# A change to a kernel

A Trainium2 kernel in Tile for eight cores. Each change is traced through the code before it is run; then its result is given, and at the end why.

## The inputs

From the reference program:

~~~python
D_MODEL = 1024
BATCH = 1
SEQ = 256
DEPTH = 2
N_A_LAYERS = DEPTH // 2
N_B_LAYERS = DEPTH - N_A_LAYERS
DN_ALPHA = (2 * DEPTH) ** 0.25
DN_BETA = (8 * DEPTH) ** -0.25
LN_EPS = 1e-5
RMS_EPS = 1e-6
NEG_INF = -1e30
Q_BLOCK = 128
NSA_HEADS = 16
NSA_KV_GROUPS = 4
NSA_GROUP_SIZE = NSA_HEADS // NSA_KV_GROUPS
NSA_HEAD_DIM = D_MODEL // NSA_HEADS
CMP_LEN = 32
CMP_STRIDE = 16
CMP_HIDDEN = 2 * NSA_HEAD_DIM
SEL_BLOCK = 64
SEL_TOPN = 16
FORCE_BONUS = 1e4
WINDOW = 512
NSA_Q_COLS = NSA_HEADS * NSA_HEAD_DIM
NSA_KV_COLS = NSA_KV_GROUPS * NSA_HEAD_DIM
NSA_IN_COLS = NSA_Q_COLS + 6 * NSA_KV_COLS + 3 * NSA_HEADS
MLA_HEADS = 16
MLA_NOPE = 64
MLA_ROPE = 32
MLA_V = 64
MLA_Q_LORA = 768
MLA_KV_LORA = 256
ROPE_THETA = 10000.0
PEER_HEADS = 8
PEER_NKEYS = 128
PEER_EXPERTS = PEER_NKEYS * PEER_NKEYS
PEER_QDIM = 256
PEER_HALF = PEER_QDIM // 2
PEER_TOPK = 16
PEER_CHUNK = 128
kernel_name = "yoco_nsa_mla_peer_deepnorm"
~~~

The reference program's inputs, by name, type and shape, before any split over the cores:

~~~text
x: bfloat16 [1, 256, 1024]
nsa_w_in: bfloat16 [1, 1024, 2608]
nsa_cmp_k_w1: bfloat16 [1, 2048, 128]
nsa_cmp_k_w2: bfloat16 [1, 128, 64]
nsa_cmp_k_pe: bfloat16 [1, 32, 64]
nsa_cmp_v_w1: bfloat16 [1, 2048, 128]
nsa_cmp_v_w2: bfloat16 [1, 128, 64]
nsa_cmp_v_pe: bfloat16 [1, 32, 64]
nsa_w_out: bfloat16 [1, 1024, 1024]
nsa_ln_g: bfloat16 [1, 1024]
nsa_ln_b: bfloat16 [1, 1024]
mla_w_dkv: bfloat16 [1024, 256]
mla_kv_norm_g: bfloat16 [256]
mla_w_kr: bfloat16 [1024, 32]
mla_w_uk: bfloat16 [256, 16, 64]
mla_w_uv: bfloat16 [256, 16, 64]
mla_w_dq: bfloat16 [1, 1024, 768]
mla_q_norm_g: bfloat16 [1, 768]
mla_w_uq: bfloat16 [1, 768, 16, 96]
mla_w_out: bfloat16 [1, 1024, 1024]
mla_ln_g: bfloat16 [1, 1024]
mla_ln_b: bfloat16 [1, 1024]
peer_w_q: bfloat16 [2, 1024, 2048]
peer_subkeys: bfloat16 [2, 8, 2, 128, 128]
peer_u: bfloat16 [2, 16384, 1024]
peer_v: bfloat16 [2, 16384, 1024]
peer_ln_g: bfloat16 [2, 1024]
peer_ln_b: bfloat16 [2, 1024]
~~~

## The kernel

This version passes the check below. Parts that the changes do not touch are left out, as marked.

~~~python
import numpy as np
import ml_dtypes
import concourse.bass as bass
from concourse import mybir
from concourse.kernels.custom_comms import mesh
AF = mybir.ActivationFunctionType
ALU = mybir.AluOpType
AX = mybir.AxisListType
BF = mybir.dt.bfloat16
F32 = mybir.dt.float32
I32 = mybir.dt.int32
U32 = mybir.dt.uint32
GRP = [list(range(8))]
NPBF = ml_dtypes.bfloat16
ALPHA = 4.0 ** 0.25
# ... lines 16 to 26 left out
def _tables():
# ... lines 28 to 44 left out
    st = np.concatenate([-s, s], 0).astype(np.float32)
    sc = np.float32(96.0 ** -0.5)
# ... lines 47 to 50 left out
def kernel(tc, ins, outs):
# ... lines 52 to 56 left out
    K = kp.__enter__()
    pp = tc.psum_pool(name="pp", bufs=1)
    PS = pp.__enter__()
    def bank(shape, dt=F32, tag="mm", bufs=6, name=None):
        return PS.tile(shape, dt, tag=tag, bufs=bufs, name=name or tag, padded_shape=None)
    def const(key, shape, dt, ap=None, eng=None):
# ... lines 63 to 68 stand in the diff
    nc.sync.dma_start(out=xn[:], in_=ins["x"][0].rearrange("(u p) d -> p u d", p=128))
    ident = const("ident", [128, 128], BF, eng=nc.scalar)
    w_in = ins["nsa_w_in"][0]
    pen = N.tile([32, 2, 64], BF, name="pen")
    nc.scalar.dma_start(out=pen[:, 0], in_=ins["nsa_cmp_k_pe"][0])
    nc.scalar.dma_start(out=pen[:, 1], in_=ins["nsa_cmp_v_pe"][0])
    wkv = N.tile([128, 8, 6, 64], BF, name="wkv")
# ... lines 76 to 78 left out
    wq = N.tile([128, 8, 128], BF, name="wq")
    nc.sync.dma_start(out=wq[:], in_=w_in[:, bass.ds(pid * 128, 128)].rearrange("(c q) x -> q c x", q=128))
    w1 = N.tile([128, 32, 128], BF, name="w1")
    for b in range(2):
        for a, nm in ((0, "nsa_cmp_k_w1"), (64, "nsa_cmp_v_w1")):
            nc.sync.dma_start(out=w1[a:a + 64, 16 * b:16 * b + 16], in_=ins[nm][0].rearrange("(l d) h -> d l h", d=64)[:, 16 * b:16 * b + 16])
    w2 = N.tile([128, 2, 64], BF, name="w2")
    nc.sync.dma_start(out=w2[:, 0], in_=ins["nsa_cmp_k_w2"][0])
# ... lines 87 to 99 stand in the diff
    kcm = N.tile([65, 15], F32, name="kcm")
    for h in range(2):
        nc.gpsimd.dma_start(out=qa[h][64:65, :], in_=tabs["qaug"][bass.ds(pid, 1), :, h, :].rearrange("o r t -> (o r) t"))
    nc.gpsimd.dma_start(out=ksT[64:65, :], in_=tabs["kaug"][:])
    nc.gpsimd.dma_start(out=kwT[64:65, :], in_=tabs["kaug"][:])
    nc.gpsimd.dma_start(out=kcm[64:65, :], in_=tabs["caug"][:])
    dmask = const("dmask", [128, 128], BF, eng=nc.gpsimd)
    cmask = const("cmask", [128, 2, 15], BF, eng=nc.gpsimd)
    cvalid = const("cvalid", [128, 2], F32, eng=nc.gpsimd)
    ropeq = const("ropeq", [128, 256], F32, eng=nc.gpsimd)
# ... lines 110 to 118 stand in the diff
    dve.memset(epsl[:], 1e-5)
    epsr = K.tile([128, 1], F32, name="epsr")
    dve.memset(epsr[:], 1e-6)
    iot7 = K.tile([128, 128], I32, name="iot7")
    pool.iota(iot7[:], [[1, 128]], base=0, channel_multiplier=0)
    iot8 = K.tile([128, 256], I32, name="iot8")
# ... lines 125 to 140 stand in the diff
        nc.sync.dma_start(out=w[:], in_=ins["peer_w_q"][l].rearrange("(c q) x -> q c x", q=128))
# ... lines 142 to 155 stand in the diff
        for c in range(2):
            pe.transpose(p[:, c, :], kn[:, c, :], ident[:])
        dve.tensor_copy(kt[:], p[:])
        return kt
    class U:
# ... lines 161 to 169 stand in the diff
            for _ in range(min(n, 16 - self.i)):
                i = self.i
                self.i += 1
                p = bank([128, 8, 128], BF, tag="tr", bufs=2)
                for c in range(8):
                    pe.transpose(p[:, c, :], self.un[i // 2][:, i % 2, c * 128:(c + 1) * 128], ident[:])
                if (i % 2 if engs is None else engs == "a"):
                    act.copy(self.ut[:, :, i * 128:(i + 1) * 128], p[:])
                else:
                    dve.tensor_copy(self.ut[:, :, i * 128:(i + 1) * 128], p[:])
# ... lines 180 to 208 stand in the diff
        for c in range(4):
            for u in range(2):
                pe.transpose(p[:, c, u * 128:(u + 1) * 128], xn[:, u, (4 * b + c) * 128:(4 * b + c + 1) * 128], ident[:])
        (act.copy if b else dve.tensor_copy)(xT[:, 4 * b:4 * b + 4, :], p[:])
    hres = K.tile([128, 8, 32], F32, tag="hres", name="hres", bufs=2)
    for u in range(2):
        dve.tensor_copy(hres[:, :, u * 16:(u + 1) * 16], xT[:, :, bass.ds(pid * 16 + u * 128, 16)])
    p = bank([128, 32], BF, tag="tr", bufs=2)
    pe.transpose(p[:], pen[:].rearrange("l a d -> l (a d)"), ident[0:32, 0:32])
# ... lines 218 to 235 left out
    for m, dst in ((2, ksT), (4, kwT)):
# ... lines 237 to 263 left out
    def softmax(pl, s, nmx, Z, tagp):
        P = pl.tile([128, 384], F32, tag=tagp, name=tagp, bufs=2)
        for u, (lo, hi) in enumerate(((0, 128), (128, 384))):
            dve.reduce_max(nmx[u], s[:, lo:hi], axis=AX.X, negate=True)
            act.activation(P[:, lo:hi], s[:, lo:hi], AF.Exp, bias=nmx[u], accum_out=Z[u])
        return P
    def transp(pl, P, tagp, dt):
        pt = bank([128, 384])
        for lo in (0, 128, 256):
            pe.transpose(pt[:, lo:lo + 128], P[:, lo:lo + 128], identf[:])
        sb = pl.tile([128, 384], dt, tag=tagp, name=tagp, bufs=2)
        act.copy(sb[:, 0:192], pt[:, 0:192])
        dve.tensor_copy(sb[:, 192:384], pt[:, 192:384])
        return sb
    nmx = N.tile([128, 2, 3, 2], F32, name="nmx")
    Z = N.tile([128, 2, 3, 2], F32, name="Z")
    gz = N.tile([128, 2, 3, 2], F32, name="gz")
    oT = N.tile([128, 256], F32, name="oT")
    Pb = [[softmax(N, scores(qa[h], kT), [nmx[:, h, br, u:u + 1] for u in range(2)], [Z[:, h, br, u:u + 1] for u in range(2)], f"P{br}")
           for br, kT in ((1, ksT), (2, kwT))] for h in range(2)]
    hT = N.tile([128, 2, 2, 15], BF, name="hTc")
    hf = N.tile([128, 2, 15], F32, name="hfc")
    for a in range(2):
# ... lines 287 to 302 left out
        dve.tensor_tensor(out=hf[:, a, :], in0=hx, in1=hz, op=ALU.mult)
        dve.tensor_copy(hT[:, a, 0, :], hf[:, a, :])
        dve.tensor_tensor(out=hT[:, a, 1, :], in0=hf[:, a, :], in1=hT[:, a, 0, :], op=ALU.subtract)
    pk = bank([64, 15])
    for j in range(2):
        pe.matmul(pk[:], lhsT=w2[:, 0, :], rhs=hT[:, 0, j, :], start=j == 0, stop=j == 1)
    dve.tensor_copy(kcm[0:64, :], pk[:])
    pk = bank([15, 64])
    for j in range(2):
# ... lines 312 to 320 stand in the diff
        for u in range(2):
            pe.matmul(sc[:, u, :], lhsT=ident[:], rhs=cmask[:, u, :], start=True, stop=False)
            pe.matmul(sc[:, u, :], lhsT=qa[h][:, u * 128:(u + 1) * 128], rhs=kcm[:], start=False, stop=True)
        for u in range(2):
            dve.reduce_max(nmx[:, h, 0, u:u + 1], sc[:, u, :], axis=AX.X, negate=True)
            act.activation(Pc[:, u, :], sc[:, u, :], AF.Exp, bias=nmx[:, h, 0, u:u + 1], accum_out=Z[:, h, 0, u:u + 1])
        dve.reciprocal(gz[:, h], Z[:, h])
        dve.tensor_tensor(out=gz[:, h], in0=gz[:, h], in1=gate[:].rearrange("p u (h b) -> p h b u", h=2)[:, h], op=ALU.mult)
        dve.tensor_tensor(out=gz[:, h, 0, :], in0=gz[:, h, 0, :], in1=cvalid[:], op=ALU.mult)
# ... lines 330 to 333 left out
        po = bank([64, 256])
        Ts = [transp(N, Pb[h][i], f"PT{i}", F32) for i in range(2)]
        pc = bank([15, 256])
        for u in range(2):
            pe.transpose(pc[:, u * 128:(u + 1) * 128], Pc[:, u, :], identf[:])
        PcT = N.tile([15, 256], F32, tag="PcT", name="PcT", bufs=2)
        act.copy(PcT[:], pc[:])
        for i in range(2):
            pe.matmul(po[:], lhsT=vsw[:, 0, i, :], rhs=Ts[i][:, 0:256], start=i == 0, stop=False)
# ... lines 343 to 349 stand in the diff
            tc, r[:], oT[:].rearrange("q (u s p) -> q u s p", u=2, s=8),
            rearrange="R q u S p -> S q R u p", replica_groups=GRP)
        return r
# ... lines 353 to 365 stand in the diff
        dve.tensor_single_scalar(t.bitcast(I32), v.bitcast(I32), 1, op=ALU.logical_shift_right)
        dve.tensor_scalar(y.bitcast(I32), t.bitcast(I32), -1, 0x5F3759DF, op0=ALU.mult, op1=ALU.add)
        for _ in range(3):
# ... lines 369 to 418 stand in the diff
        ut = uu.ut
        qT = Q.tile([128, 2, 2, 128], F32, name="qT")
        pq = bank([128, 2, 256])
        for j in range(2):
            for a in range(2):
                for c in range(8):
                    pe.matmul(pq[:, a, :], lhsT=pw[:, c, a * 128:(a + 1) * 128], rhs=hT[j][:, :, c, :], start=j + c + a == 0, stop=j * c == 7 and a == 1)
# ... lines 426 to 432 stand in the diff
            for k in range(2):
                i = 2 * i2 + k
                for c in range(8):
                    pe.matmul(ph[:, k, :], lhsT=ut[:, c, i * 128:(i + 1) * 128], rhs=hT[0][:, :, c, :], start=c == 0, stop=c == 7)
            act.activation(Hg[:, 2 * i2:2 * i2 + 2, :], ph[:], AF.Gelu_apprx_tanh)
        hmat(0)
        sp = []
        for u in range(2):
            s_ = bank([128, 2, 128])
# ... lines 442 to 445 left out
        def topk(u):
            s_ = sp[u]
            vals = Q.tile([128, 2, 16], F32, tag="vals", name="vals", bufs=2)
            ki = Q.tile([128, 2, 16], U32, tag="ki", name="ki", bufs=2)
            sc = Q.tile([128, 2, 128], F32, tag="sc", name="sc", bufs=2)
            cand = Q.tile([128, 256], F32, tag="cand", name="cand", bufs=2)
            top = Q.tile([128, 16], F32, tag="top", name="top", bufs=2)
            pi = Q.tile([128, 16], U32, tag="pi", name="pi", bufs=2)
# ... lines 454 to 481 stand in the diff
                dve.max_index(pi[:, 8:16], top[:, 8:16], cand[:])
            rt = Q.tile([128, 3, 16], BF, tag="rt", name="rt", bufs=2)
            zs = Q.tile([128, 1], F32, tag="zs", name="zs", bufs=2)
            eg = Q.tile([128, 16], F32, tag="eg", name="eg", bufs=2)
            act.activation(eg[:], top[:], AF.Exp, bias=ng[:], accum_out=zs[:])
            return ki, top, pi, rt, zs, eg
        def lookup(u, st):
            ki, top, pi, rt, zs, eg = st
            pos = pi[:].bitcast(I32) if exact else top[:].bitcast(I32)
            kb = Q.tile([128, 2, 16], BF, tag="kb", name="kb", bufs=2)
# ... lines 492 to 498 left out
            for a in range(2):
                dve.tensor_tensor(out=eq[:, a], in0=iots[:], in1=abf[:, a].unsqueeze(1).to_broadcast([128, 16, 16]), op=ALU.is_equal)
            dve.tensor_tensor(out=eq[:], in0=eq[:], in1=kb[:].unsqueeze(3).to_broadcast([128, 2, 16, 16]), op=ALU.mult)
            dve.reciprocal(zs[:], zs[:])
            dve.tensor_scalar_mul(rt[:, 2, :], eg[:], zs[:])
            with nc.allow_low_precision(reason="indices below 128 are exact"):
                w = 8
                while w > 1:
# ... lines 507 to 513 stand in the diff
            px = bank([128, 3, 16])
            for a in range(3):
# ... lines 516 to 549 stand in the diff
                pds[u] = bank([128, 4, 8, 16])
            pd = pds[u]
            for il in range(16):
                pe.matmul(pd[:, dc % 4].rearrange("q s t -> q (s t)"), lhsT=v[:, il, dc * 128:(dc + 1) * 128],
                          rhs=Wt[u][:, il].rearrange("j r t -> j (r t)"), start=il == 0, stop=il == 15)
            if dc % 2:
                c0 = dc % 4 - 1
                dst = os_[u][:, dc // 4].rearrange("q s (d t) -> q d s t", d=4)[:, c0:c0 + 2]
                (act.copy if dc % 4 == 1 else dve.tensor_copy)(dst, pd[:, c0:c0 + 2])
        def rsend(u, half):
            a2a(orr[u][:, half], os_[u][:, half], "R q S x -> S q R x")
        pfs = {}
        def rsum(u, half):
            if half == 0:
                pfs[u] = bank([128, 8, 16])
            pf = pfs[u]
            for r in range(8):
                pe.matmul(pf[:, half * 4:half * 4 + 4, :], lhsT=ident[:], rhs=orr[u][:, half, r, :].rearrange("q (d t) -> q d t", d=4), start=r == 0, stop=r == 7)
        hmat(1)
        st0 = topk(0)
        hmat(2)
        rr0 = lookup(0, st0)
# ... lines 572 to 588 stand in the diff
            if dc % 2 == 1:
                gmat(1, AB1, dc // 2)
            if dc == 7:
# ... lines 592 to 642 stand in the diff
            pe.matmul(pcq[:, m], lhsT=wd[:, c, m * 128:(m + 1) * 128], rhs=hb[:, :, c, :], start=c == 0, stop=c == 7)
    pkr = bank([96, 2, 2, 32])
    for a in range(2):
        for c in range(8):
            pe.matmul(pkr[64:96, a], lhsT=wkr[:, c, a, :], rhs=hb[:, :, c, :], start=c == 0, stop=c == 7)
    cn = M.tile([128, 8, 32], F32, name="cn")
    c2 = M.tile([128, 8, 32], F32, name="c2")
    act.copy(c2[:], pcq[:, :, 1, :])
# ... lines 651 to 660 stand in the diff
    rt_ = M.tile([128, 2, 2, 32], F32, name="rmsn")
    rsqrt(rt_[:, 0], rs[:], rt_[:, 1])
    rs = rt_[:, 0]
    act.activation(warm[:], epsr[:], AF.Exp)
    dve.tensor_tensor(out=cn[:, 0:6], in0=cn[:, 0:6], in1=qng.unsqueeze(2).to_broadcast([128, 6, 32]), op=ALU.mult)
# ... lines 666 to 672 stand in the diff
    dve.tensor_tensor(out=kr1[64:96, 0:2], in0=pkr[64:96, :, 0, :], in1=kr2[64:96], op=ALU.add)
    dve.tensor_tensor(out=kr1[64:96, 0:2], in0=kr1[64:96, 0:2], in1=ropek[64:96], op=ALU.mult)
    dve.tensor_tensor(out=kr1[64:96, 2], in0=kr1[64:96, 0], in1=kr1[64:96, 1], op=ALU.add)
    dve.tensor_copy(cg[64:96, 0, 8, :], kr1[64:96, 2])
# ... lines 677 to 688 stand in the diff
    pqr = bank([128, 256])
    pkk = bank([128, 256])
    for j in range(2):
        for m in range(6):
            pe.matmul(pqr[:], lhsT=wur[:, m].rearrange("q a x -> q (a x)"), rhs=nat(m, j), start=m + j == 0, stop=m * 2 + j == 11)
        if j == 0:
            for m in range(6):
                pe.matmul(pqn[:], lhsT=wun[:, m].rearrange("q a x -> q (a x)"), rhs=nat(m, j), start=m == 0, stop=False)
# ... lines 697 to 707 left out
    for h in range(2):
        dve.tensor_tensor(out=Qh[64:96, h], in0=q1[32 * h:32 * h + 32], in1=q2[32 * h:32 * h + 32], op=ALU.add)
        act.mul(Qh[0:64, h], pqn[64 * h:64 * h + 64], 96.0 ** -0.5)
        act.copy(Kh[0:64, h], pkk[64 * h:64 * h + 64])
        dve.tensor_tensor(
            out=Kh[64:96, h].rearrange("q (u r p) -> q r u p", u=2, r=8),
            in0=cr[0][64:96, :, 8, :].rearrange("q r (u p) -> q r u p", u=2),
            in1=cr[1][64:96, :, 8, :].rearrange("q r (u p) -> q r u p", u=2), op=ALU.add)
# ... lines 716 to 722 stand in the diff
            pe.matmul(pv[:, u, :], lhsT=ckn[:, m, u * 128:(u + 1) * 128], rhs=wuv[:, m].rearrange("q h x -> q (h x)"), start=m == 0, stop=m == 1)
    act.copy(vm[:], pv[:])
    nmx = M.tile([128, 2, 2], F32, name="mnmx")
    Z = M.tile([128, 2, 2], F32, name="mZ")
    oT = M.tile([128, 256], F32, name="moT")
    Ps = [softmax(M, scores(Qh[:, h], Kh[:, h]), [nmx[:, h, u:u + 1] for u in range(2)], [Z[:, h, u:u + 1] for u in range(2)], "mP") for h in range(2)]
    u1.blocks(2)
    for h in range(2):
# ... lines 731 to 735 left out
        if h == 0:
            u1.blocks(1)
        po = bank([64, 256])
        lo, hi = 64 * h, 64 * h + 64
        pe.matmul(po[:], lhsT=vm[:, 0, lo:hi], rhs=T[:, 0:256], start=True, stop=False)
        pe.matmul(po[:, 128:256], lhsT=vm[:, 1, lo:hi], rhs=T[:, 256:384], start=False, stop=True)
        act.copy(oT[64 * h:64 * h + 64, :], po[:])
    act.activation(warm[:], epsr[:], AF.Gelu_apprx_tanh)
# ... lines 744 to 757 stand in the diff
    dst = outs[0][0].rearrange("(u r p) d -> u p r d", u=2, r=8)
    for u in range(2):
        pt = bank([16, 8, 128], BF, tag="tr", bufs=2)
        for c in range(8):
            pe.transpose(pt[:, c, :], hb[:, 0, c, u * 16:(u + 1) * 16], ident[:])
        ot = O.tile([16, 1024], BF, name=f"ot{u}")
        (act.copy if u == 0 else dve.tensor_copy)(ot[:], pt[:].rearrange("t c d -> t (c d)"))
# ... lines 765 to 771 left out
~~~

## The check

Each version is built for the chip and then run in the instruction-level simulator with its race detector on. The run must end, and the outputs must be finite and agree with the reference within bounds. A version can fail by a data race, a semaphore race, a deadlock, NaN or inf, wrong values, a read of memory that it has not written, or a refusal by the build. The simulator fills memory that was never written with NaN and refuses most reads of bytes that still belong to an earlier tile. Tile gives a tile its slot at its first write; tiles of one tag take their slots in the order in which the code first writes them, while other ready work may be reordered; a deadlock over slots is found when the kernel is built.

## Change 1, to the kernel above

~~~diff
--- before.py
+++ after.py
@@ -63,6 +63,9 @@
         x = K.tile(shape, dt, name="c_" + key)
         (eng or nc.sync).dma_start(out=x[:], in_=ap if ap is not None else tabs[key][:])
         return x
+    def gated(insts, after):
+        for i in insts:
+            tc.add_manual_dep(i.ins, after.ins.name, mybir.DependencyInfo(mybir.DependencyClass.Sync, mybir.DependencyReason.DATA), reason="keep bulk loads out of the exchanges")
     np_ = tc.sbuf_pool(name="nsa", bufs=1)
     N = np_.__enter__()
     xn = N.tile([128, 2, 1024], BF, name="xn")
@@ -87,13 +90,6 @@
     nc.sync.dma_start(out=w2[:, 1], in_=ins["nsa_cmp_v_w2"][0])
     wg = N.tile([128, 8, 6], BF, name="wg")
     nc.sync.dma_start(out=wg[:], in_=w_in[:, bass.ds(pid * 6 + 2560, 6)].rearrange("(c q) x -> q c x", q=128))
-    vr = N.tile([72, 128], BF, name="vr")
-    vecs = [("nsa_ln_g", 0, 8), ("nsa_ln_b", 0, 8), ("peer_ln_g", 0, 8), ("peer_ln_b", 0, 8), ("mla_ln_g", 0, 8),
-            ("mla_ln_b", 0, 8), ("peer_ln_g", 1, 8), ("peer_ln_b", 1, 8), ("mla_q_norm_g", 0, 6), ("mla_kv_norm_g", None, 2)]
-    for k, (nm, l, n) in enumerate(vecs):
-        ap = ins[nm] if l is None else ins[nm][l]
-        r0 = 8 * k if n != 2 else 70
-        nc.gpsimd.dma_start(out=vr[r0:r0 + n], in_=ap.rearrange("(c p) -> c p", p=128))
     qa = [N.tile([65, 256], F32, name=f"qa{h}") for h in range(2)]
     ksT = N.tile([65, 256], F32, name="ksT")
     kwT = N.tile([65, 256], F32, name="kwT")
@@ -110,9 +106,23 @@
     identf = const("identf", [128, 128], F32, eng=nc.gpsimd)
     ropek = K.tile([96, 2, 32], F32, name="ropek")
     nc.gpsimd.dma_start(out=ropek[64:96], in_=tabs["ropek"][bass.ds(pid, 1)].rearrange("o r a t -> (o r) a t"))
+    vr = K.tile([72, 128], BF, name="vr")
+    vecs = [("nsa_ln_g", 0, 8), ("nsa_ln_b", 0, 8), ("peer_ln_g", 0, 8), ("peer_ln_b", 0, 8), ("mla_ln_g", 0, 8),
+            ("mla_ln_b", 0, 8), ("peer_ln_g", 1, 8), ("peer_ln_b", 1, 8), ("mla_q_norm_g", 0, 6), ("mla_kv_norm_g", None, 2)]
+    for k, (nm, l, n) in enumerate(vecs):
+        ap = ins[nm] if l is None else ins[nm][l]
+        r0 = 8 * k if n != 2 else 70
+        nc.gpsimd.dma_start(out=vr[r0:r0 + n], in_=ap.rearrange("(c p) -> c p", p=128))
     vecT = K.tile([128, 72], F32, name="vecT")
     lng = {k: (vecT[:, 16 * i:16 * i + 8], vecT[:, 16 * i + 8:16 * i + 16]) for i, k in enumerate(("nsa", "p0", "mla", "p1"))}
     qng, kng = vecT[:, 64:70], vecT[:, 70:72]
+    wz = K.tile([128, 256], BF, name="wz")
+    dve.memset(wz[:], 0.0)
+    def warmup(n):
+        p = bank([128, 256], F32, tag="tr", bufs=2)
+        for _ in range(n):
+            pe.matmul(p[:], lhsT=wz[:, 0:128], rhs=wz[:], start=True, stop=True)
+    warmup(16)
     ones = K.tile([128, 128], F32, name="ones")
     dve.memset(ones[:], 1.0 / 1024)
     epsl = K.tile([128, 1], F32, name="epsl")
@@ -125,16 +135,22 @@
     pool.iota(iot8[:], [[1, 256]], base=0, channel_multiplier=0)
     iots = K.tile([128, 16, 16], BF, name="iots")
     pool.iota(iots[:], [[1, 16], [0, 16]], base=0, channel_multiplier=0, allow_small_or_imprecise_dtypes=True)
-    iotn = K.tile([128, 128], BF, name="iotn")
-    pool.iota(iotn[:], [[1, 128]], base=0, channel_multiplier=0, allow_small_or_imprecise_dtypes=True)
+    iotm = K.tile([128, 128, 8], BF, name="iotm")
+    pool.iota(iotm[:], [[1, 128], [0, 8]], base=0, channel_multiplier=0, allow_small_or_imprecise_dtypes=True)
+    hTs = [K.tile([128, 8, 8, 32], BF, name=f"hT{j}") for j in range(2)]
+    rgs = [K.tile([128, 2304], BF, name=f"rg{j}") for j in range(2)]
+    orrs = [K.tile([128, 2, 8, 64], BF, name=f"or{j}") for j in range(2)]
+    rrs = [K.tile([16, 3, 8, 16], BF, name=f"rr{j}") for j in range(2)]
     warm = K.tile([128, 1], F32, name="warm")
     act.activation(warm[:], epsr[:], AF.Exp)
     wp = tc.sbuf_pool(name="wp", bufs=1, side="right")
     W = wp.__enter__()
+    def load_wout_part(w, ap, i):
+        return nc.sync.dma_start(out=w[:, 2 * i:2 * i + 2], in_=ap.rearrange("(c q) d -> q c d", q=128)[:, 2 * i:2 * i + 2])
     def load_wout(ap):
         w = W.tile([128, 8, 1024], BF, tag="wout", name="wout", bufs=2)
-        for i in range(2):
-            nc.sync.dma_start(out=w[:, 4 * i:4 * i + 4], in_=ap.rearrange("(c q) d -> q c d", q=128)[:, 4 * i:4 * i + 4])
+        for i in range(4):
+            load_wout_part(w, ap, i)
         return w
     def load_peer_small(l):
         w = W.tile([128, 8, 256], BF, tag="pwq", name="pwq", bufs=1)
@@ -142,14 +158,12 @@
         kn = W.tile([128, 2, 128], BF, tag="kn", name="kn", bufs=2)
         nc.sync.dma_start(out=kn[:], in_=ins["peer_subkeys"][l, 0].rearrange("c k d -> k c d"))
         return w, kn
-    def load_u(l, b):
-        t = W.tile([128, 2, 1024], BF, tag="un", name="un", bufs=2)
-        nc.sync.dma_start(out=t[:], in_=ins["peer_u"][l].rearrange("(i j) d -> j i d", j=128)[:, 2 * b:2 * b + 2])
-        return t
+    def load_u(t, l, b):
+        return nc.sync.dma_start(out=t, in_=ins["peer_u"][l].rearrange("(i j) d -> j i d", j=128)[:, 2 * b:2 * b + 2])
     def new_v():
         return W.tile([128, 16, 1024], BF, tag="v", name="v", bufs=1)
     def load_v(v, l, b):
-        nc.sync.dma_start(out=v[:, 2 * b:2 * b + 2], in_=ins["peer_v"][l].rearrange("(i j) d -> j i d", j=128)[:, 2 * b:2 * b + 2])
+        return nc.sync.dma_start(out=v[:, 2 * b:2 * b + 2], in_=ins["peer_v"][l].rearrange("(i j) d -> j i d", j=128)[:, 2 * b:2 * b + 2])
     def prep_keys(kn):
         kt = W.tile([128, 2, 128], F32, tag="kt", name="kt", bufs=2)
         p = bank([128, 2, 128], BF, tag="tr", bufs=2)
@@ -161,9 +175,13 @@
         def __init__(self, l):
             self.l, self.i = l, 0
             self.un = []
-        def load(self, n):
+        def load(self, pl, n, bufs):
+            r = []
             for _ in range(n):
-                self.un.append(load_u(self.l, len(self.un)))
+                t = pl.tile([128, 2, 1024], BF, tag="un", name="un", bufs=bufs)
+                r.append(load_u(t[:], self.l, len(self.un)))
+                self.un.append(t)
+            return r
         def start(self):
             self.ut = W.tile([128, 8, 2048], BF, tag="ut", name="ut", bufs=1)
         def blocks(self, n, engs=None):
@@ -180,29 +198,37 @@
     u0, u1 = U(0), U(1)
     pw0, kn0 = load_peer_small(0)
     v0 = new_v()
-    u0.load(2)
+    u0.load(N, 4, 4)
     wout_a = load_wout(ins["nsa_w_out"][0])
-    for b in range(6):
-        u0.load(1)
-        load_v(v0, 0, b)
-    load_v(v0, 0, 6)
-    load_v(v0, 0, 7)
+    u0.load(N, 4, 4)
+    load_v(v0, 0, 0)
     wd = W.tile([128, 8, 1024], BF, tag="wout", name="wd", bufs=2)
-    nc.sync.dma_start(out=wd[:, :, 0:768], in_=ins["mla_w_dq"][0].rearrange("(c q) x -> q c x", q=128))
-    nc.sync.dma_start(out=wd[:, :, 768:1024], in_=ins["mla_w_dkv"].rearrange("(c q) x -> q c x", q=128))
     wkr = W.tile([128, 8, 2, 32], BF, name="wkr")
-    krs = ins["mla_w_kr"].rearrange("(c q) x -> q c x", q=128)
-    nc.sync.dma_start(out=wkr[:, :, 0, :], in_=krs)
     wun = W.tile([128, 6, 2, 64], BF, name="wun")
     wur = W.tile([128, 6, 4, 32], BF, name="wur")
-    uq = ins["mla_w_uq"][0].rearrange("(c q) h x -> q c h x", q=128)
-    for h in range(2):
-        nc.sync.dma_start(out=wun[:, :, h], in_=uq[:, :, h, 0:64])
-        nc.sync.dma_start(out=wur[:, :, h], in_=uq[:, :, h, 64:96])
     wuk = W.tile([128, 2, 2, 64], BF, name="wuk")
-    nc.sync.dma_start(out=wuk[:], in_=ins["mla_w_uk"].rearrange("(c q) h x -> q c h x", q=128))
     wuv = W.tile([128, 2, 2, 64], BF, name="wuv")
-    nc.sync.dma_start(out=wuv[:], in_=ins["mla_w_uv"].rearrange("(c q) h x -> q c h x", q=128))
+    def load_mla(part):
+        r = []
+        def ld(dst, src):
+            r.append(nc.sync.dma_start(out=dst, in_=src))
+        dq = ins["mla_w_dq"][0].rearrange("(c q) x -> q c x", q=128)
+        if part < 3:
+            ld(wd[:, :, 256 * part:256 * part + 256], dq[:, :, 256 * part:256 * part + 256])
+        else:
+            ld(wd[:, :, 768:1024], ins["mla_w_dkv"].rearrange("(c q) x -> q c x", q=128))
+            ld(wkr[:, :, 0, :], ins["mla_w_kr"].rearrange("(c q) x -> q c x", q=128))
+            uq = ins["mla_w_uq"][0].rearrange("(c q) h x -> q c h x", q=128)
+            for h in range(2):
+                ld(wun[:, :, h], uq[:, :, h, 0:64])
+                ld(wur[:, :, h], uq[:, :, h, 64:96])
+            ld(wuk[:], ins["mla_w_uk"].rearrange("(c q) h x -> q c h x", q=128))
+            ld(wuv[:], ins["mla_w_uv"].rearrange("(c q) h x -> q c h x", q=128))
+            pool.tensor_copy(wkr[:, :, 1, 0:16], wkr[:, :, 0, 16:32])
+            pool.tensor_copy(wkr[:, :, 1, 16:32], wkr[:, :, 0, 0:16])
+            pool.tensor_copy(wur[:, :, 2:4, 0:16], wur[:, :, 0:2, 16:32])
+            pool.tensor_copy(wur[:, :, 2:4, 16:32], wur[:, :, 0:2, 0:16])
+        return r
     xT = N.tile([128, 8, 256], BF, name="xT")
     for b in range(2):
         p = bank([128, 4, 256], BF, tag="tr", bufs=2)
@@ -312,9 +338,6 @@
         pe.matmul(pk[:], lhsT=hT[:, 1, j, :], rhs=w2[:, 1, :], start=j == 0, stop=j == 1)
     vcm = N.tile([15, 64], F32, name="vcm")
     dve.tensor_copy(vcm[:], pk[:])
-    p = bank([128, 72], BF, tag="tr", bufs=2)
-    pe.transpose(p[:], vr[:], ident[0:72, 0:72])
-    dve.tensor_copy(vecT[:], p[:])
     for h in range(2):
         sc = bank([128, 2, 15])
         Pc = N.tile([128, 2, 15], F32, tag="Pc", name="Pc", bufs=2)
@@ -343,7 +366,6 @@
             pe.matmul(po[:, 128:256], lhsT=vsw[:, 1, i, :], rhs=Ts[i][:, 256:384], start=False, stop=False)
         pe.matmul(po[:], lhsT=vcm[:], rhs=PcT[:], start=False, stop=True)
         act.copy(oT[64 * h:64 * h + 64, :], po[:])
-    act.activation(warm[:], epsr[:], AF.Gelu_apprx_tanh)
     def a2a_heads(oT, dt):
         r = K.tile([128, 8, 2, 16], dt, tag="orecv", name="orecv", bufs=1)
         mesh.tile_mesh_einops_device(
@@ -353,13 +375,13 @@
     def out_proj(orecv, wout):
         ohl = K.tile([128, 8, 2, 32], BF, tag="ohl", name="ohl", bufs=1)
         of = orecv[:].rearrange("q r u p -> q r (u p)")
-        dve.tensor_copy(ohl[:, :, 0], of)
+        ohl_first = dve.tensor_copy(ohl[:, :, 0], of)
         dve.tensor_tensor(out=ohl[:, :, 1], in0=of, in1=ohl[:, :, 0], op=ALU.subtract)
         p = bank([128, 8, 2, 32])
         for c in range(8):
             for r in range(8):
                 pe.matmul(p[:, c], lhsT=wout[:, r, c * 128:(c + 1) * 128], rhs=ohl[:, r], start=r == 0, stop=r == 7)
-        return p
+        return p, ohl_first
     def new_h():
         return (K.tile([128, 8, 32], F32, tag="hres", name="hres", bufs=2), K.tile([128, 2, 8, 32], BF, tag="hb", name="hb", bufs=2))
     def rsqrt(y, v, t):
@@ -369,50 +391,53 @@
             dve.tensor_tensor(out=t, in0=y, in1=y, op=ALU.mult)
             dve.scalar_tensor_tensor(out=t, in0=t, scalar=-0.5, in1=v, op0=ALU.mult, op1=ALU.mult)
             dve.scalar_tensor_tensor(out=y, in0=t, scalar=1.5, in1=y, op0=ALU.add, op1=ALU.mult)
-    def layer_norm(parts, hres, key, dst, final=False, sl=slice(0, 32)):
-        g, b = lng[key]
-        n = sl.stop - sl.start
-        tg = str(n)
-        sh = [128, 8, n]
-        yy = K.tile([128, 8, 2, n], F32, tag="yy" + tg, name="yy", bufs=1)
-        src = hres[:, :, sl]
-        for k, p in enumerate(parts):
-            dve.scalar_tensor_tensor(out=yy[:, :, 0, :], in0=src, scalar=ALPHA if k == 0 else 1.0, in1=p, op0=ALU.mult, op1=ALU.add)
-            src = yy[:, :, 0, :]
-        act.activation(yy[:, :, 1, :], yy[:, :, 0, :], AF.Square)
-        st = bank([128, 2, n])
-        for c in range(8):
-            pe.matmul(st[:], lhsT=ones[:], rhs=yy[:, c], start=c == 0, stop=c == 7)
-        mv = K.tile([128, 4, n], F32, tag="mv" + tg, name="mv", bufs=1)
-        t1 = K.tile(sh, F32, tag="lt" + tg, name="lt1", bufs=1)
-        dve.tensor_copy(mv[:, 0:2], st[:])
-        dve.scalar_tensor_tensor(out=mv[:, 2], in0=mv[:, 0], scalar=-1.0, in1=mv[:, 0], op0=ALU.mult, op1=ALU.mult)
-        dve.tensor_tensor(out=mv[:, 2], in0=mv[:, 2], in1=mv[:, 1], op=ALU.add)
-        dve.tensor_scalar(mv[:, 2], mv[:, 2], 0.0, 1e-5, op0=ALU.max, op1=ALU.add)
-        rsqrt(mv[:, 3], mv[:, 2], mv[:, 1])
-        dve.tensor_tensor(out=t1[:], in0=yy[:, :, 0, :], in1=mv[:, 0].unsqueeze(1).to_broadcast(sh), op=ALU.subtract)
-        dve.tensor_tensor(out=t1[:], in0=t1[:], in1=mv[:, 3].unsqueeze(1).to_broadcast(sh), op=ALU.mult)
-        dve.tensor_tensor(out=t1[:], in0=t1[:], in1=g.unsqueeze(2).to_broadcast(sh), op=ALU.mult)
-        hn, hb = dst
-        bb = b.unsqueeze(2).to_broadcast(sh)
-        dve.tensor_tensor(out=hb[:, 0, :, sl], in0=t1[:], in1=bb, op=ALU.add)
-        if not final:
-            dve.tensor_tensor(out=hn[:, :, sl], in0=t1[:], in1=bb, op=ALU.add)
-            dve.tensor_tensor(out=hb[:, 1, :, sl], in0=hn[:, :, sl], in1=hb[:, 0, :, sl], op=ALU.subtract)
+    class LN:
+        def __init__(self, key, hres, dst, sl=slice(0, 32)):
+            self.g, self.b = lng[key]
+            self.hres, self.dst, self.sl, self.n = hres, dst, sl, sl.stop - sl.start
+            tg = str(self.n)
+            self.sh = [128, 8, self.n]
+            self.yy = K.tile([128, 2, 8, self.n], F32, tag="yy" + tg, name="yy", bufs=1)
+            self.ys = K.tile([128, 2, self.n], F32, tag="ys" + tg, name="ys", bufs=1)
+            self.mv = K.tile([128, 4, self.n], F32, tag="mv" + tg, name="mv", bufs=1)
+            self.t1 = K.tile(self.sh, F32, tag="lt" + tg, name="lt1", bufs=1)
+        def begin(self, parts):
+            yy, ys = self.yy, self.ys
+            src = self.hres[:, :, self.sl]
+            for k, p in enumerate(parts):
+                dve.scalar_tensor_tensor(out=yy[:, 0], in0=src, scalar=ALPHA if k == 0 else 1.0, in1=p, op0=ALU.mult, op1=ALU.add)
+                src = yy[:, 0]
+            act.activation(yy[:, 1], yy[:, 0], AF.Square)
+            dve.tensor_reduce(ys[:, 0], yy[:, 0].rearrange("p c t -> p t c"), axis=AX.X, op=ALU.add)
+            dve.tensor_reduce(ys[:, 1], yy[:, 1].rearrange("p c t -> p t c"), axis=AX.X, op=ALU.add)
+        def stats(self):
+            self.st = bank([128, 2, self.n])
+            pe.matmul(self.st[:], lhsT=ones[:], rhs=self.ys[:], start=True, stop=True)
+        def end(self, final=False):
+            st, mv, t1, sh, sl = self.st, self.mv, self.t1, self.sh, self.sl
+            dve.tensor_copy(mv[:, 0:2], st[:])
+            dve.scalar_tensor_tensor(out=mv[:, 2], in0=mv[:, 0], scalar=-1.0, in1=mv[:, 0], op0=ALU.mult, op1=ALU.mult)
+            dve.tensor_tensor(out=t1[:], in0=self.yy[:, 0], in1=mv[:, 0].unsqueeze(1).to_broadcast(sh), op=ALU.subtract)
+            dve.tensor_tensor(out=mv[:, 2], in0=mv[:, 2], in1=mv[:, 1], op=ALU.add)
+            dve.tensor_tensor(out=t1[:], in0=t1[:], in1=self.g.unsqueeze(2).to_broadcast(sh), op=ALU.mult)
+            dve.tensor_scalar(mv[:, 2], mv[:, 2], 0.0, 1e-5, op0=ALU.max, op1=ALU.add)
+            rsqrt(mv[:, 3], mv[:, 2], mv[:, 1])
+            dve.tensor_tensor(out=t1[:], in0=t1[:], in1=mv[:, 3].unsqueeze(1).to_broadcast(sh), op=ALU.mult)
+            hn, hb = self.dst
+            bb = self.b.unsqueeze(2).to_broadcast(sh)
+            dve.tensor_tensor(out=hb[:, 0, :, sl], in0=t1[:], in1=bb, op=ALU.add)
+            if not final:
+                dve.tensor_tensor(out=hn[:, :, sl], in0=t1[:], in1=bb, op=ALU.add)
+                return dve.tensor_tensor(out=hb[:, 1, :, sl], in0=hn[:, :, sl], in1=hb[:, 0, :, sl], op=ALU.subtract)
     def gather(dst, src):
         mesh.tile_mesh_einops_device(tc, dst, src, repeat="R q x -> S q R x", replica_groups=GRP)
     def a2a(dst, src, pat):
         mesh.tile_mesh_einops_device(tc, dst, src, rearrange=pat, replica_groups=GRP)
-    def warmup(n, src):
-        p = bank([128, 8, 128], BF, tag="tr", bufs=2)
-        p = p[:].rearrange("q a b -> q (a b)").bitcast(F32)[:, 0:256]
-        for _ in range(n):
-            pe.matmul(p, lhsT=ident[:], rhs=src, start=True, stop=True)
-    def peer(h_in, pw, kt, uu, v, key, final, exact, fill):
+    def peer(h_in, pw, kt, uu, v, key, final, exact, fill, hooks):
         hn, hb = h_in
         Pp_ = tc.sbuf_pool(name="peer", bufs=1)
         Q = Pp_.__enter__()
-        hT = [Q.tile([128, 8, 8, 32], BF, name=f"hT{j}") for j in range(2)]
+        hT = hTs
         for j in range(2):
             gather(hT[j][:].rearrange("q r c t -> q r (c t)"), hb[:, j].rearrange("q c t -> q (c t)"))
         fill()
@@ -426,7 +451,8 @@
         for a in range(2):
             src = pq[:, a, :].rearrange("q (r u p) -> q u r p", r=8, u=2)
             dst = qT[:, a].rearrange("q u (r p) -> q u r p", r=8)
-            (act.copy if a else dve.tensor_copy)(dst, src)
+            qev = (act.copy if a else dve.tensor_copy)(dst, src)
+        hooks[0](qev)
         Hg = Q.tile([128, 16, 256], BF, name="Hg")
         def hmat(i2):
             ph = bank([128, 2, 256])
@@ -454,28 +480,38 @@
             if exact:
                 for a in range(2):
                     dve.max(vals[:, a, 0:8], s_[:, a, :])
+                for a in range(2):
                     dve.match_replace(sc[:, a, :], vals[:, a, 0:8], s_[:, a, :], -3.0e38)
+                for a in range(2):
                     dve.max(vals[:, a, 8:16], sc[:, a, :])
-                    dve.max_index(ki[:, a, 0:8], vals[:, a, 0:8], s_[:, a, :])
-                    dve.max_index(ki[:, a, 8:16], vals[:, a, 8:16], sc[:, a, :])
             else:
                 dve.scalar_tensor_tensor(out=sc[:].bitcast(I32), in0=s_[:].bitcast(I32), scalar=-128, in1=iot7[:].unsqueeze(1).to_broadcast([128, 2, 128]), op0=ALU.bitwise_and, op1=ALU.bitwise_or)
                 for a in range(2):
                     dve.max(vals[:, a, 0:8], sc[:, a, :])
+                for a in range(2):
                     dve.match_replace(sc[:, a, :], vals[:, a, 0:8], sc[:, a, :], -3.0e38)
+                for a in range(2):
                     dve.max(vals[:, a, 8:16], sc[:, a, :])
-                dve.tensor_single_scalar(ki[:].bitcast(I32), vals[:].bitcast(I32), 127, op=ALU.bitwise_and)
             dve.tensor_tensor(
                 out=cand[:].rearrange("p (a b) -> p a b", a=16),
                 in0=vals[:, 0].unsqueeze(2).to_broadcast([128, 16, 16]),
                 in1=vals[:, 1].unsqueeze(1).to_broadcast([128, 16, 16]), op=ALU.add)
             if not exact:
                 dve.scalar_tensor_tensor(out=cand[:].bitcast(I32), in0=cand[:].bitcast(I32), scalar=-256, in1=iot8[:], op0=ALU.bitwise_and, op1=ALU.bitwise_or)
-            dve.max(top[:, 0:8], cand[:])
-            if exact:
+            if not exact:
+                dve.max(top[:, 0:8], cand[:])
+                dve.tensor_single_scalar(ki[:].bitcast(I32), vals[:].bitcast(I32), 127, op=ALU.bitwise_and)
+                dve.match_replace(cand[:], top[:, 0:8], cand[:], -3.0e38)
+                dve.max(top[:, 8:16], cand[:])
+            else:
+                dve.max_index(ki[:, 0, 0:8], vals[:, 0, 0:8], s_[:, 0, :])
+                dve.max(top[:, 0:8], cand[:])
+                dve.max_index(ki[:, 1, 0:8], vals[:, 1, 0:8], s_[:, 1, :])
                 dve.max_index(pi[:, 0:8], top[:, 0:8], cand[:])
-            dve.match_replace(cand[:], top[:, 0:8], cand[:], -3.0e38)
-            dve.max(top[:, 8:16], cand[:])
+                dve.match_replace(cand[:], top[:, 0:8], cand[:], -3.0e38)
+                dve.max_index(ki[:, 0, 8:16], vals[:, 0, 8:16], sc[:, 0, :])
+                dve.max(top[:, 8:16], cand[:])
+                dve.max_index(ki[:, 1, 8:16], vals[:, 1, 8:16], sc[:, 1, :])
             ng = Q.tile([128, 1], F32, tag="ng", name="ng", bufs=2)
             dve.tensor_scalar_mul(ng[:], top[:, 0:1], -1.0)
             if exact:
@@ -507,7 +543,7 @@
                     dve.tensor_tensor(out=eq[:, :, 0:w], in0=eq[:, :, 0:w], in1=eq[:, :, w:2 * w], op=ALU.add)
                     w //= 2
                 dve.tensor_tensor(out=rt[:, 0:2, :], in0=eq[:, :, 0], in1=eq[:, :, 1], op=ALU.add)
-            rr = Q.tile([16, 3, 8, 16], BF, name=f"rr{u}")
+            rr = rrs[u]
             a2a(rr[:], rt[:], "R (S p) x k -> S p x R k")
             return rr
         def route(u, rr):
@@ -516,34 +552,41 @@
                 pe.matmul(px[:, a, :], lhsT=rr[:, a].rearrange("p r k -> p (r k)"), rhs=ident[0:16, 0:16], start=True, stop=True)
             return px
         def onehots(u, px):
-            ix = Q.tile([128, 3, 16], F32, tag="ix", name="ix", bufs=2)
-            dve.tensor_copy(ix[:], px[:])
-            A = Q.tile([128, 16, 128], BF, tag="A", name="A", bufs=2)
-            B = Q.tile([128, 16, 128], BF, tag="B", name="B", bufs=2)
-            for t in range(16):
-                dve.tensor_scalar(B[:, t, :], iotn[:], ix[:, 1, t:t + 1], None, op0=ALU.is_equal)
-                dve.tensor_scalar(A[:, t, :], iotn[:], ix[:, 0, t:t + 1], ix[:, 2, t:t + 1], op0=ALU.is_equal, op1=ALU.mult)
-            return A, B
-        Gs = [Q.tile([128, 128, 16], BF, name=f"Gs{u}") for u in range(2)]
-        Gr = [Q.tile([128, 8, 16, 16], BF, name=f"Gr{u}") for u in range(2)]
+            ixb = Q.tile([128, 3, 16], BF, tag="ix", name="ix", bufs=2)
+            dve.tensor_copy(ixb[:], px[:])
+            A = Q.tile([128, 2, 128, 8], BF, tag="A", name="A", bufs=1)
+            B = Q.tile([128, 2, 128, 8], BF, tag="B", name="B", bufs=1)
+            sh = [128, 128, 8]
+            def bc(a, c):
+                return ixb[:, a, 8 * c:8 * c + 8].unsqueeze(1).to_broadcast(sh)
+            for c in range(2):
+                dve.tensor_tensor(out=A[:, c], in0=iotm[:], in1=bc(0, c), op=ALU.is_equal)
+                dve.tensor_tensor(out=B[:, c], in0=iotm[:], in1=bc(1, c), op=ALU.is_equal)
+                r = dve.tensor_tensor(out=A[:, c], in0=A[:, c], in1=bc(2, c), op=ALU.mult)
+            return A, B, r
+        Gs = [None, None]
+        Gr = [rgs[u][:, 0:2048].rearrange("j (r i t) -> j r i t", r=8, i=16) for u in range(2)]
         def gmat(u, AB, t4):
-            A, B = AB
+            A, B, _ = AB
+            if t4 == 0:
+                Gs[u] = Q.tile([128, 128, 16], BF, tag="Gs", name="Gs", bufs=1)
             pgm = bank([128, 4, 128])
             for k in range(4):
                 t = 4 * t4 + k
-                pe.matmul(pgm[:, k, :], lhsT=B[:, t, :], rhs=A[:, t, :], start=True, stop=True)
+                pe.matmul(pgm[:, k, :], lhsT=B[:, t // 8, :, t % 8], rhs=A[:, t // 8, :, t % 8], start=True, stop=True)
             act.copy(Gs[u][:, :, 4 * t4:4 * t4 + 4], pgm[:].rearrange("j t i -> j i t"))
         def gsend(u):
-            a2a(Gr[u][:].rearrange("j r i t -> j r (i t)"), Gs[u][:].rearrange("j (s i) t -> j s (i t)", s=8), "R j S x -> S j R x")
+            a2a(rgs[u][:, 0:2048].rearrange("j (r x) -> j r x", r=8), Gs[u][:].rearrange("j (s i) t -> j s (i t)", s=8), "R j S x -> S j R x")
         Wt = [Q.tile([128, 16, 8, 16], BF, name=f"Wt{u}") for u in range(2)]
         def weigh(u):
             for b in range(2):
-                dve.tensor_tensor(
+                r = dve.tensor_tensor(
                     out=Wt[u][:, 8 * b:8 * b + 8],
                     in0=Hg[:, 8 * b:8 * b + 8].rearrange("j i (r t) -> j i r t", r=8)[:, :, :, u * 16:(u + 1) * 16],
                     in1=Gr[u][:, :, 8 * b:8 * b + 8, :].rearrange("j r i t -> j i r t"), op=ALU.mult)
+            return r
         os_ = [Q.tile([128, 2, 8, 64], BF, name=f"os{u}") for u in range(2)]
-        orr = [Q.tile([128, 2, 8, 64], BF, name=f"or{u}") for u in range(2)]
+        orr = orrs
         pds = {}
         def vmat(u, dc):
             if dc % 4 == 0:
@@ -572,17 +615,20 @@
         hmat(3)
         st1 = topk(1)
         hmat(4)
+        hmat(5)
         px0 = route(0, rr0)
-        hmat(5)
+        hmat(6)
         AB0 = onehots(0, px0)
+        hmat(7)
+        hooks[1](AB0[2])
         for t4 in range(4):
             gmat(0, AB0, t4)
         gsend(0)
         rr1 = lookup(1, st1)
-        hmat(6)
-        hmat(7)
+        warmup(16)
         px1 = route(1, rr1)
-        weigh(0)
+        w0 = weigh(0)
+        hooks[2](w0)
         AB1 = onehots(1, px1)
         for dc in range(8):
             vmat(0, dc)
@@ -592,51 +638,69 @@
                 gsend(1)
             if dc % 4 == 3:
                 rsend(0, dc // 4)
-        weigh(1)
+        warmup(14)
+        w1 = weigh(1)
+        hooks[3](w1)
         res = new_h()
+        ln = [LN(key, hn, res, slice(0, 16))]
         for dc in range(4):
             vmat(1, dc)
         rsend(1, 0)
         rsum(0, 0)
         rsum(0, 1)
-        for dc in range(4, 8):
+        ln[0].begin([pfs[0][:]])
+        for dc in range(4, 6):
+            vmat(1, dc)
+        ln[0].stats()
+        for dc in range(6, 8):
             vmat(1, dc)
         rsend(1, 1)
-        layer_norm([pfs[0][:]], hn, key, res, final, slice(0, 16))
+        ln[0].end(final)
         rsum(1, 0)
         rsum(1, 1)
-        layer_norm([pfs[1][:]], hn, key, res, final, slice(16, 32))
+        ln1 = LN(key, hn, res, slice(16, 32))
+        ln1.begin([pfs[1][:]])
+        ln1.stats()
+        last = ln1.end(final)
         Pp_.__exit__(None, None, None)
-        return res
+        return res, last
     ET = mybir.EngineType
     kt0 = prep_keys(kn0)
     u0.blocks(16)
+    wout_b = None
+    def hk0(i):
+        gated([load_v(v0, 0, b) for b in (4, 5, 6, 7)], i)
+    def hk1(i):
+        gated(load_mla(0) + load_mla(1) + load_mla(2), i)
+    def hk2(i):
+        nonlocal wout_b
+        wout_b = W.tile([128, 8, 1024], BF, tag="wout", name="wout", bufs=2)
+        gated(load_mla(3), i)
+    def hk3(i):
+        gated([load_wout_part(wout_b, ins["mla_w_out"][0], b) for b in (0, 1)], i)
+    msched = tc.manual_schedule(engines={ET.PE, ET.DVE, ET.Activation})
+    msched.__enter__()
     orv = a2a_heads(oT, F32)
-    mp0 = out_proj(orv, wout_a)
+    act.activation(warm[:], epsr[:], AF.Gelu_apprx_tanh)
+    p = bank([128, 72], BF, tag="tr", bufs=2)
+    pe.transpose(p[:], vr[:], ident[0:72, 0:72])
+    dve.tensor_copy(vecT[:], p[:])
+    warmup(16)
+    mp0, ev = out_proj(orv, wout_a)
+    gated([load_v(v0, 0, b) for b in (1, 2, 3)], ev)
     hcur = new_h()
-    layer_norm([mp0[:, :, 0], mp0[:, :, 1]], hres, "nsa", hcur)
+    ln = LN("nsa", hres, hcur)
+    ln.begin([mp0[:, :, 0], mp0[:, :, 1]])
+    ln.stats()
+    ln.end()
     np_.__exit__(None, None, None)
-    wout_b = load_wout(ins["mla_w_out"][0])
-    pool.tensor_copy(wkr[:, :, 1, 0:16], wkr[:, :, 0, 16:32])
-    pool.tensor_copy(wkr[:, :, 1, 16:32], wkr[:, :, 0, 0:16])
-    pool.tensor_copy(wur[:, :, 2:4, 0:16], wur[:, :, 0:2, 16:32])
-    pool.tensor_copy(wur[:, :, 2:4, 16:32], wur[:, :, 0:2, 0:16])
-    with tc.manual_schedule(engines={ET.PE, ET.DVE, ET.Activation}):
-        hcur = peer(hcur, pw0, kt0, u0, v0, "p0", False, True, lambda: None)
-    pw1, kn1 = load_peer_small(1)
-    u1.load(2)
-    v1 = new_v()
-    for b in range(6):
-        load_v(v1, 1, b)
-        u1.load(1)
-    load_v(v1, 1, 6)
-    load_v(v1, 1, 7)
+    hcur, last = peer(hcur, pw0, kt0, u0, v0, "p0", False, True, lambda: warmup(56), [hk0, hk1, hk2, hk3])
     u1.start()
     mp_ = tc.sbuf_pool(name="mla", bufs=1)
     M = mp_.__enter__()
+    v1 = new_v()
+    gated([load_wout_part(wout_b, ins["mla_w_out"][0], b) for b in (2, 3)] + u1.load(M, 4, 8), last)
     hn, hb = hcur
-    msched = tc.manual_schedule(engines={ET.PE})
-    msched.__enter__()
     pcq = bank([128, 8, 2, 32])
     for m in range(8):
         for c in range(8):
@@ -651,10 +715,11 @@
     dve.tensor_tensor(out=cn[:], in0=pcq[:, :, 0, :], in1=c2[:], op=ALU.add)
     sq = M.tile([128, 8, 32], F32, name="sq")
     act.activation(sq[:], cn[:], AF.Square)
+    sqs = M.tile([128, 2, 32], F32, name="sqs")
+    dve.tensor_reduce(sqs[:, 0], sq[:, 0:6].rearrange("p c t -> p t c"), axis=AX.X, op=ALU.add)
+    dve.tensor_reduce(sqs[:, 1], sq[:, 6:8].rearrange("p c t -> p t c"), axis=AX.X, op=ALU.add)
     pss = bank([128, 2, 32])
-    for m in range(8):
-        a = m // 6
-        pe.matmul(pss[:, a, :], lhsT=ones[:], rhs=sq[:, m, :], start=m in (0, 6), stop=m in (5, 7))
+    pe.matmul(pss[:], lhsT=ones[:], rhs=sqs[:], start=True, stop=True)
     rs = M.tile([128, 2, 32], F32, name="rs")
     dve.tensor_scalar(rs[:, 0], pss[:, 0], 1024.0 / 768.0, 1e-6, op0=ALU.mult, op1=ALU.add)
     dve.tensor_scalar(rs[:, 1], pss[:, 1], 4.0, 1e-6, op0=ALU.mult, op1=ALU.add)
@@ -666,7 +731,6 @@
     dve.tensor_tensor(out=cn[:, 6:8], in0=cn[:, 6:8], in1=kng.unsqueeze(2).to_broadcast([128, 2, 32]), op=ALU.mult)
     cg = M.tile([128, 2, 9, 32], BF, name="cg")
     pool.memset(cg[:, :, 8], 0.0)
-    u1.blocks(2)
     kr1 = M.tile([96, 3, 32], F32, name="kr1")
     kr2 = M.tile([96, 2, 32], F32, name="kr2")
     act.copy(kr2[64:96], pkr[64:96, :, 1, :])
@@ -677,12 +741,13 @@
     dve.tensor_tensor(out=cg[64:96, 1, 8, :], in0=kr1[64:96, 2], in1=cg[64:96, 0, 8, :], op=ALU.subtract)
     dve.tensor_tensor(out=cn[:, 0:6], in0=cn[:, 0:6], in1=rs[:, 0].unsqueeze(1).to_broadcast([128, 6, 32]), op=ALU.mult)
     dve.tensor_tensor(out=cn[:, 6:8], in0=cn[:, 6:8], in1=rs[:, 1].unsqueeze(1).to_broadcast([128, 2, 32]), op=ALU.mult)
-    cr = [M.tile([128, 8, 9, 32], BF, name=f"cr{j}") for j in range(2)]
+    cr = [rgs[j][:].rearrange("q (r c t) -> q r c t", r=8, c=9) for j in range(2)]
     dve.tensor_copy(cg[:, 0, 0:8, :], cn[:])
-    gather(cr[0][:].rearrange("q r c t -> q r (c t)"), cg[:, 0].rearrange("q c t -> q (c t)"))
+    gather(rgs[0][:].rearrange("q (r x) -> q r x", r=8), cg[:, 0].rearrange("q c t -> q (c t)"))
     dve.tensor_tensor(out=cg[:, 1, 0:8, :], in0=cn[:], in1=cg[:, 0, 0:8, :], op=ALU.subtract)
-    gather(cr[1][:].rearrange("q r c t -> q r (c t)"), cg[:, 1].rearrange("q c t -> q (c t)"))
+    gather(rgs[1][:].rearrange("q (r x) -> q r x", r=8), cg[:, 1].rearrange("q c t -> q (c t)"))
     u1.blocks(4)
+    pw1, kn1 = load_peer_small(1)
     def nat(m, j, lo=0, hi=128):
         return cr[j][lo:hi, :, m, :].rearrange("q r (u p) -> q u r p", u=2)
     pqn = bank([128, 256])
@@ -716,7 +781,8 @@
     vm = M.tile([128, 2, 128], BF, name="vm")
     ckn = M.tile([128, 2, 256], BF, name="ckn")
     for m in range(2):
-        dve.tensor_copy(ckn[:, m].rearrange("q (u r p) -> q u r p", u=2, r=8), nat(6 + m, 0))
+        ev = dve.tensor_copy(ckn[:, m].rearrange("q (u r p) -> q u r p", u=2, r=8), nat(6 + m, 0))
+    gated(u1.load(M, 4, 8) + [load_v(v1, 1, b) for b in (0, 1, 2)], ev)
     pv = bank([128, 2, 128])
     for u in range(2):
         for m in range(2):
@@ -744,14 +810,21 @@
     orv = a2a_heads(oT, F32)
     kt1 = prep_keys(kn1)
     u1.blocks(2)
-    mp1 = out_proj(orv, wout_b)
-    u1.blocks(1)
+    mp1, ev = out_proj(orv, wout_b)
+    gated([load_v(v1, 1, b) for b in (3, 4)], ev)
     hcur = new_h()
-    layer_norm([mp1[:, :, 0], mp1[:, :, 1]], hn, "mla", hcur)
+    ln = LN("mla", hn, hcur)
+    ln.begin([mp1[:, :, 0], mp1[:, :, 1]])
+    ln.stats()
+    u1.blocks(2, "a")
+    ln.end()
     mp_.__exit__(None, None, None)
+    def hk4(i):
+        gated([load_v(v1, 1, b) for b in (5, 6, 7)], i)
+    def nop(i):
+        return None
+    hcur, _ = peer(hcur, pw1, kt1, u1, v1, "p1", True, False, lambda: u1.blocks(16), [hk4, nop, nop, nop])
     msched.__exit__(None, None, None)
-    with tc.manual_schedule(engines={ET.PE, ET.DVE, ET.Activation}):
-        hcur = peer(hcur, pw1, kt1, u1, v1, "p1", True, False, lambda: u1.blocks(16))
     hb = hcur[1]
     op_ = tc.sbuf_pool(name="outp", bufs=1)
     O = op_.__enter__()
~~~

### Trace

1. Hunks, in order.
 - `gated`: manual Sync edges.
 - `vr` moves from N to K.
 - `wz` and `warmup` are new (PSUM tag "tr").
 - `iotn` becomes `iotm`; `hTs`, `rgs`, `orrs`, `rrs` are new in K.
 - `load_wout` uses four DMAs; `load_u`/`load_v` return instructions; tag "un" moves from W (2 slots) to N (4) and M (8).
 - MLA weight loads go into `load_mla`; the vecT transpose moves.
 - `layer_norm` becomes `LN`, with `tensor_reduce` before one matmul.
 - `topk` is reordered; `onehots` is two-chunk bf16; A, B and Gs have one slot.
 - `peer` gets hooks; warmups are placed between.
 - One manual schedule over PE, DVE and Activation now runs from the first exchange to the end of the second peer.
 - MLA: `sqs`, `cr` as views of `rgs`, loads gated.

2. Direction of the gates. `tc.add_manual_dep(i.ins, after.ins.name, ...)` records an edge on the load, naming an instruction already traced. In the first trip, `ev` is `ohl_first` and the loads are v0 parts 1, 2, 3. A load cannot become ready before `ohl_first` is placed, and `ohl_first` comes after the exchange it reads. No gated load feeds its own gate: v0 is first read by `vmat(0, 0)`, after hk0, hk1 and hk2. No cycle.

3. Are all parts loaded? v0: 0, then 1-3, then 4-7. v1: 0-2, 3-4, 5-7. wd: columns 0-767 by parts 0-2, 768-1023 by part 3. wout_b: parts 0, 1 in hk3 and 2, 3 after `last`. u0: eight tiles. u1: four and four. Complete.

4. Slots of "wout" (two): wout_a, wd, wout_b. wd is first written in hk1, wout_b in hk3. wout_b takes wout_a's slot, whose last reader is `out_proj`, far earlier on PE. Tag "v": v1's first write waits for v0's last `vmat(1, 7)`, which precedes it. Closed by those orders.

5. LN values. `ys[:, 0]` sums yy over c, and `ones` (1/1024) sums partitions, so `st` holds mean and mean square over 1024 channels. `mv[:, 1]` is consumed by the add before `rsqrt` uses it as scratch. Multiplying by g before rstd commutes. ln1 shares one-slot tags with ln[0], but its first write is in `ln1.begin` after `ln[0].end`. `begin` reads one PSUM operand at a time. For mla, `sqs` sums 0-5 and 6-7 separately, matching scales 1024/768 and 4.

6. One-hots. Token t uses chunk t // 8, column t % 8; `iotm[p, i, k] = i`. For t = 0, 9, 15: (0, 0), (1, 1), (1, 7), and `bc` covers columns 8c to 8c+7. Indices below 128 are exact in bf16, and px holds bf16 weights passed through an identity, so `ixb` loses nothing. One-slot A and B: `onehots(1)` waits for `gmat(0, AB0, 3)`, earlier on PE. One-slot Gs: `gmat(1, AB1, 0)`'s Activation copy waits for `gsend(0)`, already issued. No hang.

7. PSUM. A `warmup` tile is 256 × 4 = 1024 bytes, inside one bank; slots are 6 + 2 = 8 banks. In the tail, pds, pfs and st tiles are freed by copies written ahead of the next need on the ordered engines: `ln[0].begin` reads pfs[0] before the later evacuations on DVE, and its matmuls precede `stats` on PE.

8. `rgs` reuse. Gr takes 2048 of 2304 columns; `cr` takes 8 × 9 × 32 = 2304. The second use overwrites after `weigh` has read, a dependency on the same K tile. The exchange writes all 2304 columns before `nat` reads them; `cg[:, :, 8]` is cleared by the memset. No unwritten read here.

9. u1 blocks. Printed calls before `mp_.__exit__` are 4, 2, 1, 2 and 2: eleven. Lines 697 to 707 and 731 to 735 are left out and may hold more. If none, `lambda: u1.blocks(16)` handles blocks 11 to 15, reading `self.un` tiles of M after M closed. Releases depend on all accessors, and hT is now in K while the first Q write (`qT`) follows those transposes, so the order could still hold. Whether the builder accepts the late access is not shown, so it stays a risk only.

10. Space while N is open.
 - W: wout 32768, v 32768, ut 32768, pwq 4096, kn 1024, kt 2048, wkr 1024, wun 1536, wur 1536, wuk 512, wuv 512. Total 110592.
 - K, small constants with vr, vecT, wz, ones, iot7, iot8, iots, iotm: about 8036. Then hTs 8192, rgs 9216, orrs 4096, rrs 1536, hres 2048, hb 2048, orecv 1024, ohl 1024, LN at 32 columns 3840, at 16 columns 1920. Total about 42980.
 - N: xn 4096, pen 256, wkv 6144, wq 2048, w1 8192, w2 256, wg 96, qa 2048, ksT and kwT 2048, xT 4096, un 16384, P1/P2 6144, PT0/PT1 6144, oT 1024, PcT 2048, vsw about 1024, Pc 240, small ones about 760. Total about 63050.
 
 The sum is about 216620 bytes, before hidden N tiles.

11. The Trainium skill's SBUF page gives 224 KiB active per partition less 16 KiB of DMA-descriptor scratch, about 208 KiB, or 212992 bytes. The sum is over by about 3600. The version before had K near 17000, W 118784 and N near 47000, about 183000, which fits. Growth is un in N (16384) and the K receive buffers (23040), less 8192 in W. Would late first writes (wd, hTs, rgs) avoid it? Only if pools do not reserve their tags; the skill does not say.

12. Weighing. Values, gates, slots and PSUM close. The open points are the byte total in step 10, above the usable size on the printed tiles alone, and the possible late read of M's un tiles. A space failure would be met first, in the build. The likeliest failure is therefore a refusal for lack of SBUF, with a pass still quite possible if pools are packed by use.

Verdict before the run: the build refuses it (chance of passing: 48 in 100).

### Result

The version was refused by the build.

~~~text
ValueError: Not enough space for pool "wp" with 108 kb per partition, max_allocated=0 in MemoryType.SB. There was 101.78125 kb per partition left
Pool allocated at kernel.py:147
~~~

## Trying a fix

Step 11 of the trace found this fault. The 108 kb is step 10's 110592 bytes for W (pool "wp"); the 101.78125 kb is what K and N leave. The shortage is 6.22 kb, and returning tag "un" in N to two slots releases 8 kb.

~~~diff
--- before.py
+++ after.py
@@ -199,7 +199,7 @@
     pw0, kn0 = load_peer_small(0)
     v0 = new_v()
-    u0.load(N, 4, 4)
+    u0.load(N, 4, 2)
     wout_a = load_wout(ins["nsa_w_out"][0])
-    u0.load(N, 4, 4)
+    u0.load(N, 4, 2)
     load_v(v0, 0, 0)
     wd = W.tile([128, 8, 1024], BF, tag="wout", name="wd", bufs=2)
~~~

W then needs 108 kb against 109.78 kb, a margin of 1.78 kb. Two slots served these eight loads before the change, and `u0.blocks(16)` frees them in order, ahead of the manual schedule. Pool "mla" comes later beside K and W with eight "un" slots, 32 kb, plus roughly 21 kb on partly unprinted tiles; about 57 kb should be left. That total and the late block reads of step 9 are the remaining risks. Chance of passing: 66 in 100.

The patched version passed the check.

The pass confirms that two "un" slots in N leave room for `wp` and that the later pools fit; it was not run on a chip. The patch cures the fault. It gives up part of the change: at most two u0 tiles stand loaded ahead of `u0.blocks(16)` where the change allowed four. The receive buffers in K and the eight slots of M stay. The forecast's figures for pool "mla" rest partly on left-out lines.

## Why change 1 failed

The rule can be read from the message, whose figure for `wp` is the sum of all of W's tags, late-written ones included: a whole pool must fit beside the pools open with it, whenever its tiles are first written. Before the change the "un" slots lay in W, two in number, and most of the receive buffers lay in the pools of the peer and MLA phases, which open only after N is closed.

On a chip. The build refuses this version, so no program exists and nothing reaches a chip.

The trace in hindsight. The verdict was right, at near even odds. Steps 10 and 11 decided it: the W total is exact, and the growth that step 11 names, "un in N (16384) and the K receive buffers (23040)", is real.

The overshoot of about 3600 was a lower bound with hidden N tiles set aside; the message's shortage is 6368 bytes. If the limit is 212992, the left-out or padded part of K and N is about 2740 bytes. The size of `vsw` was a guess from left-out lines. Step 1 calls `warmup` new, but the kernel before already had `def warmup(n, src):`; the change moves and rewrites it, which does not bear on the refusal.

The result settles step 11's doubt: the pool's full size is reserved, and late first writes did not help. Step 9's late `u1.blocks(16)` reads rested on left-out calls; the patched version keeps those printed lines and passes.

To carry over. When a change adds or enlarges SBUF tiles, moves them from one pool to another or makes them outlive a phase, add up every pool open at the same time, each tag times its `bufs`, against about 208 KiB per partition, and treat a printed sum already over the limit as a refusal.
